# A change to a kernel

A Trainium2 kernel in Tile. Each change is traced through the code before it is run; then its result is given, and at the end why.

## The inputs

From the reference program:

~~~python
D_MODEL = 2048
BATCH = 1
SEQ = 512
DEPTH = 1
DEC_BATCH = 8
DEC_SEQ = 16
PAST_LEN = 512
CHUNK = 64
Q_BLOCK = 128
FOX_HEADS = 8
FOX_HEAD_DIM = 128
FOX_WIDTH = FOX_HEADS * FOX_HEAD_DIM
GDN_HEADS = 8
GDN_DK = 128
GDN_DV = 128
GDN_KEY_WIDTH = GDN_HEADS * GDN_DK
GDN_VAL_WIDTH = GDN_HEADS * GDN_DV
GDN_CONV_CH = 2 * GDN_KEY_WIDTH + GDN_VAL_WIDTH
CONV_W = 4
PLE_DIM = 256
LN_EPS = 1e-5
RMS_EPS = 1e-6
FOX_SCALE = FOX_HEAD_DIM ** -0.5
GDN_SCALE = GDN_DK ** -0.5
DEEPNORM_ALPHA = (2 * DEPTH) ** 0.25
DEEPNORM_BETA = (8 * DEPTH) ** -0.25
SEGMENTS = (FOX_WIDTH, FOX_WIDTH, FOX_WIDTH, FOX_HEADS, FOX_WIDTH,
            GDN_CONV_CH, GDN_HEADS, GDN_HEADS, GDN_VAL_WIDTH,
            D_MODEL, D_MODEL)
SPLIT_IDX = tuple(int(i) for i in np.cumsum(SEGMENTS)[:-1])
N_IN = int(sum(SEGMENTS))
kernel_name = 'fox_gdn_parallel_streaming_encoder'
~~~

The reference program's inputs, by name, type and shape:

~~~text
x_prompt: float32 [1, 512, 2048]
x_sample: float32 [8, 16, 2048]
cache_fox_k: float32 [1, 8, 512, 8, 128]
cache_fox_v: float32 [1, 8, 512, 8, 128]
cache_fox_logf: float32 [1, 8, 512, 8]
state_gdn_conv: float32 [1, 8, 3, 3072]
state_gdn: float32 [1, 8, 8, 128, 128]
p_prompt: float32 [1, 1, 512, 256]
p_sample: float32 [1, 8, 16, 256]
w_in: float32 [1, 2048, 12312]
fox_f_bias: float32 [1, 8]
gdn_conv_w: float32 [1, 4, 3072]
gdn_a_log: float32 [1, 8]
gdn_dt_bias: float32 [1, 8]
gdn_norm_w: float32 [1, 128]
w_out_fox: float32 [1, 1024, 2048]
w_out_gdn: float32 [1, 1024, 2048]
w_out: float32 [1, 2048, 2048]
ln_g: float32 [1, 2048]
ln_b: float32 [1, 2048]
w_pl_proj: float32 [1, 256, 2048]
w_pl_gate: float32 [1, 2048, 2048]
pl_norm_w: float32 [1, 2048]
~~~

## The kernel

This version passes the check below. Parts that the changes do not touch are left out, as marked.

~~~python
from collections import deque
from contextlib import ExitStack
import numpy as np
import concourse.bass as bass
import concourse.tile as tile
from concourse import mybir
F32 = mybir.dt.float32
F32R = mybir.dt.float32r
BF16 = mybir.dt.bfloat16
I32 = mybir.dt.int32
AF = mybir.ActivationFunctionType
ALU = mybir.AluOpType
AX = mybir.AxisListType
P = 128
DM = 2048
T = 640
NPT = 512
HALF = 320
H = 8
# ... lines 20 to 38 left out
class Kernel:
# ... lines 40 to 104 left out
    def until(self, cond):
        while not cond():
            self.clock += 0.88
            self.tick()
    def par(self, *gens):
        live = [[g, 0, 0.0] for g in gens]
# ... lines 111 to 126 left out
    def dps(self):
        return self.ps2.tile([P, 512], F32, tag="d", name="s", bufs=1)
    def banks_free(self):
        return not self.paced or all(self.read.get(x, 0.0) <= self.clock for x in self.banks[-self.nbanks:][:2])
    def zt(self, shape, tag, bufs=1, name=None):
        return self.zp.tile(shape, F32, tag=tag, name=name or tag, bufs=bufs)
# ... lines 133 to 194 left out
    def w_new(self, tag):
        pool = self.wp if tag == "wr" else self.zp
        return pool.tile([P, 1024], F32, tag=tag, name=tag, bufs=3)
# ... lines 198 to 202 left out
    def w_dma(self, half, lo=0, hi=1024):
# ... lines 204 to 248 left out
    def w_piece(self):
# ... lines 250 to 254 left out
        hi = self.wp.tile([P, 512], F32R, tag="wh", name="wh", bufs=self.PIECES)
        lo = self.wp.tile([P, 512], F32R, tag="wl", name="wl", bufs=self.PIECES)
# ... lines 257 to 272 left out
        hi, lo = self.wq[c, k // 4]
        s = slice((k % 4) * P, (k % 4) * P + P)
        return hi[:, s], lo[:, s]
    def split(self, src):
        nc = self.nc
        hi = self.xp.tile([P, T + 2], F32R, tag="xh", name="xh", bufs=KT)[:, 0:T]
        lo = self.xp.tile([P, T + 2], F32R, tag="xl", name="xl", bufs=KT)[:, 0:T]
# ... lines 280 to 282 left out
    def split_scaled(self, src, g, pair):
        nc = self.nc
        hi = self.xp.tile([P, T + 2], F32R, tag="xh", name="xh", bufs=KT)
        lo = self.xp.tile([P, T + 2], F32R, tag="xl", name="xl", bufs=KT)
# ... lines 287 to 324 left out
    def wide(self, banks, fin, after=None):
# ... lines 326 to 345 left out
    def pair(self, xf, fin, each=None, uv=None, half=False):
# ... lines 347 to 351 left out
        def run(i, form, bank, more=False):
# ... lines 353 to 356 left out
            for k in range(last + 1):
# ... lines 358 to 360 left out
                if half and ((c, i), 0) not in self.wq:
                    self.until(lambda: (self.w_ahead(), ((c, i), 0) in self.wq)[1])
# ... lines 363 to 502 left out
    def load_kv(self, h, what, j):
        store, t = (self.kc, "kc") if what == "k" else (self.vc, "vc")
# ... lines 505 to 507 left out
    def load_v(self, h):
        self.vn[h] = self.zt([P, 5, P], "vn", 2)
        self.nc.sync.dma_start(out=self.vn[h], in_=self.vd[:, :, h * P:(h + 1) * P].rearrange("t p d -> p t d"))
# ... lines 511 to 527 left out
    def fox(self, h, q, k):
# ... lines 529 to 531 left out
        sg = self.zt([P, T], "sg", 2)
        nc.sync.dma_start(out=sg, in_=self.sgf[h])
# ... lines 534 to 541 left out
        def parts(x, n, tag):
            hi = self.zp.tile([P, n], F32R, tag=tag + "h", name=tag + "h", bufs=1)
            lo = self.zp.tile([P, n], F32R, tag=tag + "l", name=tag + "l", bufs=1)
# ... lines 545 to 552 left out
        yield from self.par(self.fox_dec(h, q, k), self.fox_pro(h, q, k, qp, kp, sg))
    def fox_dec(self, h, q, k):
# ... lines 555 to 559 left out
        for par in range(2):
            for j in range(4):
                kc = self.kc[h, 2 * par + j // 2]
                nc.tensor.matmul(s1[32 * j:32 * j + 32, :], self.qpad[:, 2 * j + par, :],
                                 kc[:, (j % 2) * NPT:(j % 2 + 1) * NPT], start=(par == 0), stop=(par == 1))
# ... lines 565 to 572 left out
        self.qkdone[1] = h
# ... lines 574 to 591 left out
        while self.qkdone[0] < h:
# ... lines 593 to 595 left out
        vn = self.vn[h]
        od = self.dps()
        nc.tensor.matmul(od[:, 0:P], pn, vn[:, 4, :], start=True, stop=False, skip_group_check=True)
# ... lines 599 to 605 left out
        self.on = self.zt([P, P], "sq", 1, "on")
# ... lines 607 to 612 left out
    def fox_out(self, h, sg, og):
# ... lines 614 to 616 left out
        nc.vector.tensor_tensor(out=og[:, NPT:T], in0=pt[:, 0:P], in1=sg[:, NPT:T], op=ALU.mult)
        nc.sync.dma_start(out=self.ogd[h], in_=og)
        self.outdone = h
        yield 2
    def fox_pro(self, h, q, k, qp, kp, sg):
# ... lines 622 to 638 left out
        def output(i):
            vn = self.vn[h]
            ops = self.sps()
            for kb in range(i + 1):
                nc.tensor.matmul(ops[:, 0:P], vn[:, kb, :], pT[:, kb * P:(kb + 1) * P],
                                 start=(kb == 0), stop=(kb == i))
            sl = slice(i * P, (i + 1) * P)
            nc.vector.tensor_tensor(out=og[:, sl], in0=ops[:, 0:P], in1=sg[:, sl], op=ALU.mult)
# ... lines 647 to 654 left out
        def rest():
# ... lines 656 to 660 left out
            self.ends["gens"].append(self.fox_out(h, sg, og))
        for i in range(4):
            if i:
                if i == 2:
                    while self.outdone < h - 1:
# ... lines 666 to 672 left out
            if i == 2:
                self.qkdone[0] = h
# ... lines 675 to 685 left out
    def scale_e(self, re):
        nc = self.nc
        tags, e = [("kt", 2), ("vr", 2), ("lt", 2), ("qk", 2)], {}
# ... lines 689 to 743 left out
    def gdn(self, h, kq, v):
# ... lines 745 to 803 left out
        qk = self.zt([P, 5, P], "qk", 2)
        for t0 in (0, 2, 4):
# ... lines 806 to 812 left out
            for t in range(t0, min(t0 + 2, 5)):
# ... lines 814 to 816 left out
                nc.vector.scalar_tensor_tensor(out=qk[:, t, :], in0=pp[:, o + P:o + 256], scalar=rk[:, t:t + 1],
# ... lines 818 to 821 left out
        self.blocks["gens"].append(self.gdn_blocks(h, kq, lt, qk, gr, kt, vr, cs))
    def gdn_blocks(self, h, kq, lt, qk, qg, kt, vr, cs):
# ... lines 824 to 855 left out
        self.chunks["gens"].append(self.gdn_chunks(h, kq, lt, qk, qg, kt, vr, cs, u0, st))
    def gdn_chunks(self, h, kq, lt, qk, qg, kt, vr, cs, u0, st):
# ... lines 858 to 866 left out
        yield from self.par(self.gdn_pro(h, kq, lt, qk, qg, kt, vr, cs, u0),
                            self.gdn_dec(h, qk, kt, vr, cs, st))
        self.chdone = h
        self.ends["gens"].append(self.gdn_out(h, self.ob, cs))
    def gdn_out(self, h, ob, cs):
        nc = self.nc
        sg = self.zt([P, T], "og")
        nc.sync.dma_start(out=sg, in_=self.sgd[h])
# ... lines 875 to 889 left out
        og = sg
# ... lines 891 to 893 left out
        nc.vector.scalar_tensor_tensor(out=og[:, 0:NPT], in0=po, scalar=self.nw, in1=sg[:, 0:NPT],
# ... lines 895 to 897 left out
        nc.vector.scalar_tensor_tensor(out=og[:, NPT:T], in0=po[:, 0:P], scalar=self.nw, in1=sg[:, NPT:T],
# ... lines 899 to 906 left out
    def gdn_dec(self, h, qk, kt, vr, cs, st):
# ... lines 908 to 921 left out
        vn = self.zt([P, P], "vnd")
        nc.scalar.mul(vn, pd[:, 0:P], cs[:, 2, 4:5])
        vm = self.zt([P, 2, P], "vm")
        nc.gpsimd.tensor_tensor(out=vm, in0=vn[:, None, :].to_broadcast([P, 2, P]),
# ... lines 926 to 932 left out
        nc.tensor.matmul(pd[:, 0:P], qk[:, 4, :], vn, start=False, stop=True, skip_group_check=True)
# ... lines 934 to 948 left out
    def gdn_pro(self, h, kq, lt, qk, qg, kt, vr, cs, u0):
# ... lines 950 to 993 left out
        for t in range(4):
# ... lines 995 to 1008 left out
            vn = self.zt([P, P], "sq", 4, "vn")
            nc.scalar.mul(vn, pd[:, 0:P], cs[:, 2, t:t + 1])
            yield 2
            pd = self.sps()
            nc.tensor.matmul(pd[:, 0:P], kt[:, t, :], vn, start=True, stop=True)
# ... lines 1014 to 1022 left out
            nc.tensor.matmul(po[:, 0:P], qk[:, t, :], vn, start=(s is None), stop=True)
# ... lines 1024 to 1030 left out
    def run(self, ctx):
# ... lines 1032 to 1034 left out
        self.cst = ctx.enter_context(tc.tile_pool(name="cst", bufs=1))
        self.xp = ctx.enter_context(tc.tile_pool(name="xp", bufs=KT))
        self.wp = ctx.enter_context(tc.tile_pool(name="wp", bufs=2))
        self.ps = ctx.enter_context(tc.tile_pool(name="ps", bufs=4, space=bass.MemoryType.PSUM))
# ... lines 1039 to 1051 left out
        self.kc, self.vc, self.bias = {}, {}, {}
# ... lines 1053 to 1060 left out
        with tc.manual_schedule():
            with tc.tile_pool(name="ps2f", bufs=3, space=bass.MemoryType.PSUM) as self.ps2:
                with tc.tile_pool(name="zs", bufs=1) as self.zp:
                    self.front(work)
                with tc.tile_pool(name="zf", bufs=1) as self.zp:
                    self.phase_fox(work)
            with tc.tile_pool(name="ps2g", bufs=4, space=bass.MemoryType.PSUM) as self.ps2, \
                    tc.tile_pool(name="cs2", bufs=1) as c2, tc.tile_pool(name="zg", bufs=1) as self.zp:
# ... lines 1069 to 1073 left out
            with tc.tile_pool(name="ps2b", bufs=4, space=bass.MemoryType.PSUM) as self.ps2, \
                    tc.tile_pool(name="zb", bufs=1) as self.zp:
                self.tail()
    def values(self, g, temp, after=None):
# ... lines 1078 to 1088 left out
    def front(self, work):
        nc = self.nc
        raws = {}
        def tf(name):
            return self.zp.tile([P, T], F32, tag="tf", name=name, bufs=28)
# ... lines 1094 to 1107 left out
        wu = self.ps2.tile([P, 512], F32, tag="d", name="wu", bufs=1)
# ... lines 1109 to 1153 left out
        def sums(k):
# ... lines 1155 to 1161 left out
            t1 = self.zp.tile([P, 2, HALF], F32R, tag="tf", name="t1", bufs=28)
            th = self.zp.tile([P, T], F32R, tag="tf", name="th", bufs=28)
            tl = self.zp.tile([P, T], F32R, tag="tf", name="tl", bufs=28)
# ... lines 1165 to 1178 left out
        def gates(x, hf, z, u=None):
# ... lines 1180 to 1184 left out
            def close(n=self.ng + x):
                self.until(lambda: not work["gens"])
# ... lines 1187 to 1201 left out
                    pt = self.sps()[:, 0:len(ts) * P]
                    for j, t in enumerate(ts):
                        nc.tensor.transpose(pt[:, j * P:(j + 1) * P], m[x][:, t * P:(t + 1) * P], self.ident)
                    nc.scalar.copy(out=th[:, ts[0] * P:(ts[-1] + 1) * P], in_=pt)
                for d in (self.vd, self.o["fv"]):
                    nc.sync.dma_start(out=d[:, :, h * P:(h + 1) * P].rearrange("t p d -> p t d"),
                                      in_=th.rearrange("p (t d) -> p t d", d=P))
            if (x, hf) == (1, 0):
                soon.append(close)
            elif (x, hf) == (0, 1):
                late.append(close)
        def merges(x, hf, z, u=None):
            o = m[x][:, hf * HALF:(hf + 1) * HALF]
            if u is not None:
                nc.vector.tensor_tensor(out=o, in0=u, in1=z, op=ALU.add)
                z = o
            def close(n=self.nm + x):
                nc.scalar.activation(o, z, AF.Tanh, scale=0.5)
                if u is not None:
                    nc.sync.dma_start(out=self.md[n], in_=m[x])
            if (x, hf) == (0, 1):
                late.append(close)
            else:
                close()
        def heads(x, hf, z, u=None):
            o = m[x][:, hf * HALF:(hf + 1) * HALF]
            if u is not None:
                nc.vector.tensor_tensor(out=o, in0=u, in1=z, op=ALU.add)
            elif x:
                nc.scalar.copy(out=o, in_=z)
            else:
                nc.scalar.mul(o, z, FOX_SCALE)
            def close(h=self.APART[n - 6 - self.FRONT // 2]):
                if x == 0:
                    nc.scalar.mul(o, o, FOX_SCALE)
                nc.sync.dma_start(out=self.qkd[h, x], in_=m[x])
                if x:
                    nc.sync.dma_start(out=self.o["fk"][h], in_=m[x])
            if u is not None:
                late.append(close)
        self.ng = 0
        def weights():
            while work["gens"]:
                yield 1
            ws = self.zt([P, T], "nb", 1, "ws"), self.spare[1]
            yield from self.weight_sums([t[:, x:x + 256] for t in ws for x in (0, 256)], slice(0, 10), (6, 4, 2))
        self.sums["gens"].append(weights())
        for n in range(self.PAIRS):
            last = n == self.PAIRS - 1
            tiles = []
            def back(i, k):
                if (i, k) in ((0, 4), (1, 0)):
                    q = late if i else soon
                    while q:
                        q.popleft()()
                if not last:
                    return
                if i == 5 and k == 0:
                    for j in range(8):
                        if j % 3 == 0:
                            tiles.append(self.zt([P, 1024], "sr", 3, "xq"))
                        nc.sync.dma_start(out=tiles[-1][:, (j % 3) * HALF:(j % 3 + 1) * HALF],
                                          in_=self.i["xT"][2 * j][:, xb])
                if i == 6:
                    hi, lo = self.op[2 * k]
                    parts(tiles[k // 3][:, (k % 3) * HALF:(k % 3 + 1) * HALF], hi[:, xb], lo[:, xb])
            self.pair(xf, gates if n < 4 else vals if n < 6 else merges if n < 6 + self.FRONT // 2 else heads, back)
            if n < 4:
                self.ng += 2
            elif 6 <= n < 6 + self.FRONT // 2:
                self.nm += 2
        while late:
            late.popleft()()
        self.until(lambda: not self.sums["gens"])
    def phase_fox(self, work):
        nc = self.nc
        self.qpad = self.zt([P, 8, 32], "qpad")
        self.ppad = self.zt([P, 4, 8, 32], "ppad")
        nc.gpsimd.memset(self.qpad, 0.0)
        nc.gpsimd.memset(self.ppad, 0.0)
# ... lines 1282 to 1287 stand in the diff
        ws = self.zt([P, 1024], "ws")
        self.sums["gens"].append(self.weight_sums([ws[:, x:x + 256] for x in range(0, 1024, 256)], slice(10, 12),
                                                  (9, 7, 5, 20)))
        for h in range(H):
            qk = []
            if h in self.BETWEEN:
                self.mcol("eacc")
            for c in range(2):
# ... lines 1296 to 1303 stand in the diff
                    continue
                for hf in range(2):
                    sl = slice(hf * HALF, (hf + 1) * HALF)
                    if c == 0:
                        nc.scalar.mul(x[:, sl], acc[hf], FOX_SCALE)
                    else:
                        nc.scalar.copy(out=x[:, sl], in_=acc[hf])
                if c:
                    nc.sync.dma_start(out=self.o["fk"][h], in_=x)
            work["gens"].append(head(h, *qk))
        for _ in range(2 - len(self.BETWEEN)):
# ... lines 1315 to 1326 stand in the diff
                op.append((hi, lo))
        self.mcol("eacc", after=after)
        self.proj(0, op)
        self.proj(1, op)
        self.until(lambda: not self.sums["gens"])
        nc.sync.dma_start(out=self.sqd, in_=self.eacc)
    def mcol(self, tag, **kw):
        nc = self.nc
        acc = self.column(**kw)[0]
        m = self.zt([P, T], tag, 1, "m")
        for hf in range(2):
            nc.scalar.activation(m[:, hf * HALF:(hf + 1) * HALF], acc[hf], AF.Tanh, scale=0.5)
        nc.sync.dma_start(out=self.md[self.nm], in_=m)
        self.nm += 1
    def phase_gdn(self, conv, work):
        nc = self.nc
        re = self.zt([P, T], "dt", 1, "re")
        nc.sync.dma_start(out=re, in_=self.sqd)
        self.eye = self.zt([80, 8, 32], "eye")
        nc.sync.dma_start(out=self.eye.rearrange("p c i -> p (c i)"), in_=self.i["eye"])
        ws = self.zt([P, 684], "ws")
        self.sums["gens"].append(self.weight_sums([ws[:, x:x + 171] for x in range(0, 684, 171)], slice(12, None),
                                                  (8, 6, 4)))
        self.uu = self.zt([P, 5, P], "uu")
        self.t1 = self.zt([64, 4, 64], "t1")
        self.kpad = self.zt([P, 8, 32], "kpad")
        self.gpad = self.zt([P, 8, 32], "gpad")
        for x in (self.uu, self.t1, self.kpad, self.gpad):
            nc.gpsimd.memset(x, 0.0)
        self.kqs = [self.zt([P, 2, T], f"kq{i}") for i in range(2)]
        self.ready, self.done = [-1] * 3, [-1] * 3
        self.gdone = -1
        self.scaled, self.chdone, self.bdone = False, -1, -1
        self.ends["gens"].append(self.scale_e(re))
        self.untapped = 0
        for h in range(H):
            for c in range(4):
                acc = self.column()[0]
                kq = self.kqs[h % 2]
                if c == 1:
                    v = self.zt([P, T], "v")
                if c == 3:
                    sg = self.zt([P, T], "sg")
                    self.silu_evac(acc, sg, "gth")
                    nc.sync.dma_start(out=self.sgd[h], in_=sg)
                else:
                    self.until(lambda: self.untapped == 0)
                    ct = 8 * (0, 2, 1)[c] + h
                    self.untapped += 1
                    stp = self.strip_evac(acc, ct)
                    conv["gens"].append(self.conv_silu(stp, ct, h, c,
                                                       v if c == 1 else kq[:, 1 - c // 2, :]))
            if h == 7:
                self.every = 1
            work["gens"].append(self.gdn(h, kq, v))
            for _ in range(self.FILL[h] if h < 7 else self.FILL[7] - 2):
                self.mcol("sg")
        raw, nop = {}, [None] * KT
        due, order = deque(), (0, 2, 4, 6, 1, 3, 5, 7)
        def load(k, tag, to=raw):
            to[k] = self.zt([P, {"ws": 684, "lanes": 1024}.get(tag, T)], tag, 2 if tag in ("kt", "vr", "lt", "qk", "gr") else 1,
                            "ogr")[:, 0:T]
            nc.sync.dma_start(out=to[k], in_=self.ogd[k])
        def load1(i):
            load(order[i], ("strip", "cy", "sg")[i % 3])
            due.append((self.now + 8, i))
        def each1(s):
            if s == 8:
                self.until(lambda: not conv["gens"])
                nc.sync.dma_start(out=self.o["conv"], in_=self.tails)
            if s in (8, 10, 12):
                load1((s - 8) // 2)
        def take():
            i = due.popleft()[1]
            nop[order[i]] = self.split(raw[order[i]])
            if i + 3 < 8:
                load1(i + 3)
        def after(s):
            if due and due[0][0] <= self.now and due[0][1] <= s:
                take()
# ... lines 1407 to 1419 left out
        def form_splits(k, step):
# ... lines 1421 to 1423 left out
            t1 = self.xp.tile([P, T + 2], F32R, tag="xh", name="t1", bufs=KT)
            t2 = self.xp.tile([P, T + 2], F32R, tag="xl", name="t2", bufs=KT)
# ... lines 1426 to 1435 left out
        def forms():
# ... lines 1437 to 1447 left out
            load2(3, "sg")
# ... lines 1449 to 1454 left out
            load2(7, "sg")
# ... lines 1456 to 1474 left out
        self.until(lambda: len(xf["X11"]) == 4)
# ... lines 1476 to 1492 left out
        again = dict(zip(range(8, 15), ("dt", "v", "kt", "vr", "lt", "qk", "gr")))
        for n in range(self.PLAIN, 8):
            def each(i, k):
                if (i, k) == (1, 3):
                    store()
                if n in (5, 6) and k == 0 and i in (2, 3, 4, 5):
                    x = 4 * n - 14 + i
                    if x < 15:
                        self.until(lambda: self.gdone >= x - 8)
# ... lines 1502 to 1512 left out
        self.until(lambda: self.gdone == 7)
        nop[15] = self.split(self.last)
        self.until(lambda: self.gdone == 7 and not self.sums["gens"])
# ... lines 1516 to 1524 left out
    def e_evac(self, n, ps):
        nc = self.nc
        if n == 0:
            self.until(lambda: self.decdone == 7 and not self.sums["gens"])
            self.eacc = self.zt([P, T], "eacc")
            tiles = [self.zt([P, 1024], *x, "e")[:, 0:T] for x in (("kc", 4), ("kc", 4), ("ws", 1), *[("vc", 4)] * 4)]
# ... lines 1531 to 1584 left out
    def tail(self):
# ... lines 1586 to 1588 left out
        slots, where = deque(range(34)), {}
        def new(dt=F32, wide=False):
            i = slots.popleft()
            t = self.zp.tile([P, T + 4], dt, tag=f"t{i}", name="t", bufs=1)
# ... lines 1593 to 1612 left out
        tw, ab, tf, held = {}, {}, {}, {}
# ... lines 1614 to 1644 left out
        def even7():
            x = mg[14]
            hi = self.xp.tile([P, T + 2], F32R, tag="xh", name="xh", bufs=KT)[:, 0:T]
            lo = self.xp.tile([P, T + 2], F32R, tag="xl", name="xl", bufs=KT)[:, 0:T]
# ... lines 1649 to 1827 left out
        def flush(n):
            if n == 0:
                self.until(lambda: not self.work["gens"])
# ... lines 1831 to 2004 left out
    same = blk[:, None] == blk[None, :]
# ... lines 2006 to 2024 left out
        for j in range(8):
            eye[:, c, j, 8 * c + j] = 1.0
    return cb, smask, eye.reshape(80, 256)
def _layout(a):
    f = np.float32
    w_in = a["w_in"][0]
    off = np.cumsum([0, 1024, 1024, 1024, 8, 1024, 3072, 8, 8, 1024, 2048, 2048])
    seg = {n: w_in[:, off[i]:off[i + 1]] for i, n in
           enumerate(["q", "k", "v", "f", "ga", "qkv", "a", "be", "gb", "ma", "mb"])}
    bq, bk, bg = (_wblock(seg[n]) for n in ("q", "k", "ga"))
    gq, gk, gv = (_wblock(seg["qkv"][:, i * 1024:(i + 1) * 1024]) for i in range(3))
    gg = _wblock(seg["gb"])
    ma, mb = _wblock(seg["ma"]), _wblock(seg["mb"])
    bl = []
    m = [x for j in range(16) for x in (ma[j], mb[j])]
    bv = [seg["v"][:, g * 512:(g + 1) * 512].reshape(4, 4, P, 512).transpose(0, 2, 1, 3).reshape(4, P, DM)
          for g in range(1)]
    nf = Kernel.FRONT
    m_ = iter(m[nf + 3:])
    bl += [bq[0], bk[0], *bv[0]]
    for b in [*bg, *_wblock(seg["v"])[4:], *m[:nf], *[x[h] for h in Kernel.APART for x in (bq, bk)]]:
        bl.append(b.reshape(P, KT // 2, 2, P).transpose(0, 2, 1, 3).reshape(P, DM))
    rest = iter(m[nf:nf + 3])
    for h in range(1, H):
        bl += [next(rest) for _ in range(h in Kernel.BETWEEN)]
        if h not in Kernel.APART:
            bl += [bq[h], bk[h]]
    bl += rest
    pj = _wblock(a["w_pl_proj"][0])
    pj = [pj[8 * i:8 * i + 8].transpose(1, 0, 2).reshape(P, DM) for i in range(2)]
    bl += [pj[0], pj[1]]
    for h in range(H):
        bl += [gq[h], gv[h], gk[h], gg[h]]
        bl += [next(m_) for _ in range(Kernel.FILL[h])]
    for n in ("w_out_fox", "w_out_gdn"):
        wo = _wblock(a[n][0])
        if n == "w_out_fox":
            wo = [b if i < 2 * Kernel.PLAIN else b.reshape(P, 4, 2, P).transpose(0, 2, 1, 3).reshape(P, 1024)
                  for i, b in enumerate(wo)]
        bl += [np.concatenate([wo[2 * i], wo[2 * i + 1]], 1) for i in range(8)]
    for b in _wblock(a["w_out"][0]):
        bl.append(b.reshape(P, KT // 2, 2, P).transpose(0, 2, 1, 3).reshape(P, DM))
    gate = list(_wblock(a["w_pl_gate"][0]))
    bl += gate[:Kernel.GATES]
    for b in gate[Kernel.GATES:]:
        bl.append(b.reshape(P, KT // 2, 2, P).transpose(0, 2, 1, 3).reshape(P, DM))
    w = np.stack(bl).reshape(len(bl), P, 2, 1024).transpose(0, 2, 1, 3).reshape(2 * len(bl), P, 1024)
    x = np.concatenate([a["x_prompt"][0], a["x_sample"].reshape(P, DM)], 0)
    pp = np.concatenate([a["p_prompt"][0, 0], a["p_sample"][0].reshape(P, 256)], 0)
    wsm = np.zeros((DM, 32), f)
    wsm[:, 0:8], wsm[:, 8:16], wsm[:, 16:24] = seg["f"], seg["a"], seg["be"]
    kc = a["cache_fox_k"][0][:, ::-1].transpose(2, 3, 0, 1)
    kc = kc.reshape(H, P, 2, 2, 2, NPT).transpose(0, 4, 2, 1, 3, 5).reshape(H, 4, P, 1024)
    vc = a["cache_fox_v"][0][:, ::-1].reshape(8, 4, P, H, P)
    vc = vc.transpose(3, 0, 2, 1, 4).reshape(H, 2, 2, 2, P, 4, P)
    vc = vc.transpose(0, 3, 1, 4, 2, 5, 6).reshape(H, 4, P, 1024)
    lf = a["cache_fox_logf"][0][:, ::-1].transpose(2, 0, 1)
    lfr = np.concatenate([np.zeros((H, 8, 1), f), lf[:, :, :-1]], 2).reshape(64, NPT)
    conv = a["state_gdn_conv"][0].transpose(2, 0, 1).reshape(24, P, 24).transpose(1, 0, 2)
    cvec = np.zeros((P, 145), f)
    cvec[:, 0:96] = a["gdn_conv_w"][0].T.reshape(24, P, 4).transpose(1, 0, 2).reshape(P, 96)
    cvec[:, 96] = a["gdn_norm_w"][0]
    cvec[:, 97:113] = a["ln_g"][0].reshape(16, P).T
    cvec[:, 113:129] = a["ln_b"][0].reshape(16, P).T
    cvec[:, 129:145] = a["pl_norm_w"][0].reshape(16, P).T
    rowb = np.zeros((32, 4), f)
    rowb[0:8, 0], rowb[8:16, 0], rowb[8:16, 1] = a["fox_f_bias"][0], a["gdn_dt_bias"][0], a["gdn_a_log"][0]
    rowb[:, 2] = -1.0
    rowb[8:16, 2] = 1.0
    rowb[0:8, 3], rowb[8:32, 3] = 1.0, -1.0
    rowb = np.tile(rowb, (4, 1))
    cb, smask, eye = _consts()
    arr = {"w": w, "xT": x.T.reshape(KT, P, T), "pT": pp.T.reshape(2, P, T),
           "wsm": wsm.reshape(KT, P, 32).transpose(1, 0, 2), "kc": kc, "vc": vc, "lfr": lfr, "conv": conv,
           "st": a["state_gdn"][0].transpose(1, 2, 0, 3), "cvec": cvec, "rowb": rowb, "cb": cb, "smask": smask,
           "eye": eye}
    return {n: np.ascontiguousarray(v, dtype=f) for n, v in arr.items()}
_OUTS = {"y": (KT, P, T), "fk": (H, P, T), "fv": (5, P, 1024), "logf": (H, T), "conv": (P, 24, 27),
         "stp": (H, P, P), "sts": (H, P, 8, P)}
def kernel(**inputs):
# ... lines 2105 to 2111 stand in the diff
        Kernel(tc, ins, outs).run(ctx)
    res = _run(nc, [{f"in_{n}": v for n, v in arr.items()}], core_ids=[0]).results[0]
    g = {n: np.asarray(res[f"out_{n}"]) for n in _OUTS}
    y = g["y"].reshape(DM, T).T
    def heads(z):
        z = z.transpose(2, 0, 1)
        return z[:NPT].reshape(1, 1, NPT, H, P), z[NPT:].reshape(1, 8, 16, H, P)
    kp, ks = heads(g["fk"])
    fv = g["fv"].reshape(T, H, P)
    vp, vs = fv[:NPT].reshape(1, 1, NPT, H, P), fv[NPT:].reshape(1, 8, 16, H, P)
    lf = g["logf"].T
    cv = g["conv"].transpose(1, 0, 2).reshape(3072, 27)
    outs = (y[:NPT].reshape(1, NPT, DM), y[NPT:].reshape(8, 16, DM),
            kp, vp, lf[:NPT].reshape(1, 1, NPT, H), cv[:, 0:3].T.reshape(1, 1, 3, 3072),
            g["stp"].reshape(1, 1, H, P, P),
            ks, vs, lf[NPT:].reshape(1, 8, 16, H),
            cv[:, 3:27].reshape(3072, 8, 3).transpose(1, 2, 0).reshape(1, 8, 3, 3072),
            g["sts"].transpose(2, 0, 1, 3).reshape(1, 8, H, P, P))
    return tuple(np.ascontiguousarray(o) for o in outs)
~~~

## The check

Each version is built for the chip and then run in the instruction-level simulator with its race detector on. The run must end, and the outputs must be finite and agree with the reference within bounds. A version can fail by a data race, a semaphore race, a deadlock, NaN or inf, wrong values, a read of memory that it has not written, or a refusal by the build. The simulator fills memory that was never written with NaN and refuses most reads of bytes that still belong to an earlier tile. Tile gives a tile its slot at its first write; tiles of one tag take their slots in the order in which the code first writes them, while other ready work may be reordered; a deadlock over slots is found when the kernel is built.

## Change 1, to the kernel above

~~~diff
--- before.py
+++ after.py
@@ -1282,6 +1282,7 @@
         self.foxdone = self.outdone = self.decdone = -1
         self.qkdone = [-1, -1]
         def head(h, *a):
+            self.begun = h
             yield from self.fox(h, *a)
             self.foxdone = h
         self.vn = {}
@@ -1296,8 +1297,8 @@
                 stored = (h, c) in self.qkd
                 if not stored:
                     acc = self.column()[0]
-                self.until(lambda: min(self.qkdone) >= h - 2)
-                x = self.zt([P, T], "qk"[c], 2)
+                self.until(lambda: min(self.qkdone) >= h - 3)
+                x = self.zt([P, T], "qk"[c], 3)
                 qk.append(x)
                 if stored:
                     nc.sync.dma_start(out=x, in_=self.qkd[h, c])
@@ -1315,12 +1316,13 @@
             self.mcol("eacc")
         op, pr = [], []
         for k in range(2):
-            pr.append(self.zt([P, 1024], "kc", 4, "pr")[:, 0:T])
+            pr.append(self.zt([P, T], f"pr{k}"))
             nc.sync.dma_start(out=pr[k], in_=self.i["pT"][k])
         def after(s):
             if s in (12, 14):
-                hi = self.zp.tile([P, T], F32R, tag=("q", "sg")[s // 14], name="ph", bufs=2)
-                lo = self.zp.tile([P, T], F32R, tag=("k", "vn")[s // 14], name="pl", bufs=2)
+                self.until(lambda: self.begun == 7)
+                hi = self.zp.tile([P, T], F32R, tag=("q", "sg")[s // 14], name="ph", bufs=(3, 2)[s // 14])
+                lo = self.zp.tile([P, T], F32R, tag=("k", "vn")[s // 14], name="pl", bufs=(3, 2)[s // 14])
                 src = pr[(s - 12) // 2]
                 nc.scalar.copy(out=hi, in_=src)
                 nc.vector.tensor_tensor(out=lo, in0=src, in1=hi.bitcast(F32), op=ALU.subtract)
@@ -2105,7 +2107,7 @@
     import concourse.bacc as _bacc
     from concourse.bass_utils import run_bass_kernel_spmd as _run
     arr = _layout({k: np.asarray(v) for k, v in inputs.items()})
-    nc = _bacc.Bacc("TRN2", target_bir_lowering=False, num_devices=1)
+    nc = _bacc.Bacc("TRN2", target_bir_lowering=False, num_devices=1, dynamic_dma_scratch_size=1024)
     ins = {n: nc.dram_tensor(f"in_{n}", v.shape, F32, kind="ExternalInput").ap() for n, v in arr.items()}
     outs = {n: nc.dram_tensor(f"out_{n}", s, F32, kind="ExternalOutput").ap() for n, s in _OUTS.items()}
     with tile.TileContext(nc) as tc, ExitStack() as ctx:
~~~

### Trace

1. The diff, hunk by hunk.
   - `head` gains `self.begun = h` before `yield from self.fox(h, *a)`. It is a Python attribute only.
   - The q/k staging tiles (tags "q" and "k", [128, 640] F32) go from 2 to 3 slots. Their guard goes from `h - 2` to `h - 3`.
   - `pr` leaves tag "kc" (4 slots of [P, 1024]) for new tags "pr0" and "pr1", each [128, 640].
   - `after(s)` gains `self.until(lambda: self.begun == 7)`. Its tiles under "q"/"k" ask for 3 slots, and those under "sg"/"vn" ask for 2.
   - `Bacc` gets `dynamic_dma_scratch_size=1024`.

2. Slot rotation of "q" and "k". Head 0 takes the first slot, head 1 the second, head 2 the third, and head 3 reuses head 0's. At h = 3 the guard is `min(self.qkdone) >= 0`, so both the prompt and decode sides of head 0 must have reported. At h = 5 it is >= 2, the owner of the slot reused. At h = 7 it is >= 4, again the owner. Heads 0 to 2 compare with -3, -2 and -1, and `self.qkdone = [-1, -1]` meets all three. Distance and slot count moved together. The meaning of `qkdone` is unchanged: `self.qkdone[1] = h` and `self.qkdone[0] = h` stand in the two generators. The cache-key export `fk` reads x right after it is written, so Tile's release covers it.

3. Can the three-deep queue let one head's work overwrite another's state? `work["gens"].append(head(h, *qk))` passes the tiles as arguments, so each head keeps its own pair. Single-slot tiles such as those of `parts` are made inside `fox`. `self.foxdone = h` follows the whole of `fox(h)`. Whether the left-out tick runs this list strictly from the front is not printed, but the value `begun` only makes sense that way. More pending generators do not alter what one generator does.

4. Is `self.begun` defined when read? The initialising line sets `foxdone`, `outdone` and `decdone`, not `begun`. The first read is in the last `mcol`, after the loop over h. Getting through h = 7 needs `min(self.qkdone) >= 4`. `qkdone` is set only inside `fox`, which follows `self.begun = h`. The attribute therefore exists, with a value of at least 4.

5. Can `until(begun == 7)` spin for ever? It ticks, and all eight heads have been appended. Head 6 needs `outdone >= 5` at its i == 2, supplied by the generator in `ends`. The existing `until` calls wait on progress of the same kind. The column's PSUM accumulators stay held meanwhile, but the old guard after `acc = self.column()[0]` also ticked with finished accumulators held. The wait now falls inside a running accumulation. Other groups use tiles of their own from `sps` or `dps`, and two live tiles do not share a bank. No `first_mm` of theirs clears this column's bits; the Trainium skill's PSUM page limits that clear to the bank and quadrants written.

6. First pair, s = 12. `s // 14` is 0, so the tags are "q" and "k" with `(3, 2)[0]` = 3, equal to the staging request. Tiles 0 to 7 came before, so tile 8 reuses head 5's slot. With `begun == 7`, heads 5 and 6 have finished `fox`, so every read of q5 and k5 is already written out. The new guard is what makes this safe with the later pacing. `src = pr[0]`.

7. Second pair, s = 14. `s // 14` is 1, the tags are "sg" and "vn", and the count is 2, matching `zt([P, T], "sg", 2)` and `zt([P, 5, P], "vn", 2)`. Sizes: 640 × 4 = 2560 bytes for both. If vn7 is loaded, `pl` reuses vn6. If it is not loaded, `pl` takes vn5's slot and vn7 later takes vn6's.

8. "sg" is tighter. If sg7 is already written, `ph` needs sg6's slot. sg6 is read in `fox_out(6)` by `in1=sg[:, NPT:T]`, and that generator lives in `ends`, appended by `rest`. `begun == 7` does not imply `outdone >= 6`; head 7 itself checks that only at its i == 2. If `fox_out(6)` were still unwritten at s = 14, the scalar copy into `ph` would wait for a read standing later on VectorE behind `lo`, a slot deadlock.

9. How much room is there? The new wait is met at s = 12, and the demand for sg6's slot comes at s = 14. `fox_out` is short: lines 614 to 616, one final multiply, one DMA. It was queued in `rest`, before head 6 could end, it seems. The earlier version had no guard for it either, so it relied on pacing. The three-slot queue may let heads lag by one more, and then the wait lands right at the start of head 7. The tick body and the body of `fox_out` are left out, so this stays a possible fault and not a shown one.

10. `pr` tiles. Each has its own tag and is written by DMA from `pT[k]`, [128, 640], before s = 12. The copies read `src` over the full 640 columns. The "kc" tag loses two tiles between head 7's cache loads and the two that `e_evac` takes after `self.decdone == 7`. That removes a hazard: with head 7 possibly not begun, the old `pr` could have come ahead of its kc loads. Only fewer tiles compete for four slots now.

11. Space. Added per partition: q 2560, k 2560, pr0 2560, pr1 2560, in all 10240 bytes. The Trainium skill's SBUF page gives a 16 KiB descriptor scratch; taking the argument as bytes per partition, 16384 - 1024 = 15360 are returned. The fox pool grows by 5120 bytes less than that. The other phases gain room.

12. Is the smaller scratch safe? The skill's DMA page says only DMAs issued from GpSimd keep their descriptor rings in SBUF; HWDGE has none. Every printed DMA is `nc.sync.dma_start`, and the printed gpsimd lines are memsets and a `tensor_tensor`. A gpsimd DMA in a left-out line cannot be excluded, but none is shown.

13. Operand legality. The copies still go SBUF to SBUF on ScalarE, and the subtraction has two SBUF inputs both starting at partition 0, so no quadrant mismatch arises. The dtypes are unchanged.

14. Weighing. Nothing fails on every schedule. The riskiest new access is `ph` under "q", closed by `self.until(lambda: self.begun == 7)` together with the count of 3. The remaining risk is sg6's slot at s = 14, whose reader `begun` does not cover; it would show as a build-time deadlock. The forecast is that the kernel builds and agrees with the reference.

Verdict before the run: it passes the check (chance of passing: 69 in 100).

### Result

The version deadlocked.

~~~text
DeadlockException: Deadlock detected!
Tile ph_9412 (needed by I-9414, InstTensorCopy from kernel.py::1327) is waiting for a slot of tag 'sg' of pool 'zf' (bufs=2); all of that tag's slots are held by sg_9008, sg_9333.
If the tiles on a line above must be live at the same time, raise bufs= for their tag or give some of them another tag.
  line 2113, in kernel: with tile.TileContext(nc) as tc, ExitStack() as ctx:
~~~

## Trying a fix

Step 8 found this fault: `ph_9412`, copied at line 1327, needs one of the two "sg" slots, held by `sg_9008` and `sg_9333`, likely heads 6 and 7. The added wait on `begun` must also require `outdone >= 6`, which places head 6's last read earlier.

~~~diff
--- before.py
+++ after.py
@@ -1321,5 +1321,5 @@
         def after(s):
             if s in (12, 14):
-                self.until(lambda: self.begun == 7)
+                self.until(lambda: self.begun == 7 and self.outdone >= 6)
                 hi = self.zp.tile([P, T], F32R, tag=("q", "sg")[s // 14], name="ph", bufs=(3, 2)[s // 14])
                 lo = self.zp.tile([P, T], F32R, tag=("k", "vn")[s // 14], name="pl", bufs=(3, 2)[s // 14])
~~~

With `outdone >= 6`, the multiply that reads head 6's "sg" tile is written before `ph`, so its slot can be released whether head 7's tile comes before or after. Head 7 waits for the same value, so the generators in `ends` should supply it. The left-out tick could still stall in this longer wait with the column's accumulators held, or the larger pool could hide a later fault. Counts and space stay unchanged, so a pass is likely. Chance of passing: 84 in 100.

The patched version passed the check.

The run confirms that head 6's output has to be written before the "sg" pair; the patched version was not run on a chip. The patch cures the fault but adds more order than needed: `self.outdone >= 6` is also tested at s = 12, where `ph` and `pl` borrow "q" and "k". The smaller scratch size was not tested alone, and no other printed place needs mending.

## Why change 1 failed

Inside `tc.manual_schedule()`, a tile cannot take a slot whose owner's last use is written later on the same engine, or behind an instruction that waits for the tile. The rule comes from the stated slot behaviour of Tile together with the written order that `tc.manual_schedule()` keeps on each engine, and the message names the tag it failed on. `begun == 7` shows at most that `fox(6)` ended, and that much rests on the left-out tick running the heads in turn; `self.outdone = h` shows that `fox_out(6)` was written. Before the change no printed line guarded that order for the borrowed tile, so what protected it was likely the pacing.

On a chip. The build stops while the instructions are being ordered, so no program exists and nothing reaches a chip.

The trace in hindsight. Step 8 found the pair and the consequence. Step 9 went wrong in setting it aside: "`fox_out` is short ... It was queued in `rest`, before head 6 could end". Being queued in `ends` is not being written, `rest` need not even have queued it before head 6 ended, and shortness was taken for order without a guard. The printed code showed the gap: head 7 itself waits with `while self.outdone < h - 1:` at `i == 2`, so `outdone` may still be below 6 once `begun == 7`. Step 14 then let an unguarded order count as a pass.

Step 9 also said that the earlier version relied on pacing. There the q/k guard was `h - 2`, so head 7's staging required both values of `qkdone` to be at least 5, against 4 after the change. That kept the queue shorter by a head but still did not guard `outdone`.

Step 11's arithmetic holds: 10240 added, 15360 returned, 5120 left.

To carry over. When a tile borrows a tag whose last reader sits in a separately queued generator, check that something places that reader earlier in the written order, such as a wait on a counter set after it. A counter set when the next head begins does not show this.
